# Partition of the y_d zero-fill in the GpSimd stream, from block NE to the end of the buffer

A Trainium2 kernel in raw Bass, reviewed for correctness before it was run.

## The reference

~~~python
import math
import jax, jax.numpy as jnp
from jax import lax
import numpy as np
D_MODEL = 1024
BATCH = 1
SEQ = 512
DEPTH = 1
N_Q_HEADS = 16
N_KV_HEADS = 2
HEAD_DIM = 64
Q_GROUP = N_Q_HEADS // N_KV_HEADS
WINDOW = 128
BLOCK = 128
ATTN_W = N_Q_HEADS * HEAD_DIM
KV_W = N_KV_HEADS * HEAD_DIM
N_BUCKETS = 32
MAX_DISTANCE = 128
LRU_W = D_MODEL
LRU_BLOCKS = 8
LRU_BW = LRU_W // LRU_BLOCKS
CONV_W = 4
LRU_C = 8.0
N_EXPERTS = 16
N_GROUPS = 4
EXPERTS_PER_GROUP = N_EXPERTS // N_GROUPS
TOP_K = 2
EXPERT_FF = 512
ALPHA = (2 * DEPTH) ** 0.25
BETA = (8 * DEPTH) ** -0.25
LN_EPS = 1e-5
IN_SPLITS = (ATTN_W, KV_W, KV_W, LRU_W, LRU_W, D_MODEL, D_MODEL)
IN_W = sum(IN_SPLITS)
kernel_name = "hybrid_swa_rglru_grouped_moe_deepnorm_adaln"
def _layer_norm(x, g, b):
    xf = x.astype(jnp.float32)
    mu = xf.mean(-1, keepdims=True)
    var = jnp.square(xf - mu).mean(-1, keepdims=True)
    return ((xf - mu) * lax.rsqrt(var + LN_EPS) * g + b).astype(x.dtype)
def _t5_causal_bucket(dist):
    max_exact = N_BUCKETS // 2
    d = np.maximum(dist, 0)
    df = np.maximum(d, 1).astype(np.float32)
    large = max_exact + (np.log(df / max_exact) / math.log(MAX_DISTANCE / max_exact)
                         * (N_BUCKETS - max_exact)).astype(np.int32)
    large = np.minimum(large, N_BUCKETS - 1)
    return np.where(d < max_exact, d, large).astype(np.int32)
def _sliding_window_attention(q, k, v, rel_bias, sink):
    b, s, _ = q.shape
    nb = s // BLOCK
    q = q.reshape(b, nb, BLOCK, N_KV_HEADS, Q_GROUP, HEAD_DIM)
    def band(t):
        t = t.reshape(b, nb, BLOCK, N_KV_HEADS, HEAD_DIM)
        prev = jnp.pad(t[:, :-1], ((0, 0), (1, 0), (0, 0), (0, 0), (0, 0)))
        return jnp.concatenate([prev, t], axis=2)
    kb, vb = band(k), band(v)
    logits = jnp.einsum('bnqkgd,bnskd->bnkgqs', q, kb,
                        preferred_element_type=jnp.float32) * (HEAD_DIM ** -0.5)
    qi = np.arange(BLOCK)[:, None]
    sj = np.arange(2 * BLOCK)[None, :]
    dist = qi + BLOCK - sj
    in_window = (dist >= 0) & (dist < WINDOW)
    key_valid = (np.arange(nb)[:, None] * BLOCK - BLOCK + sj) >= 0
    mask = in_window[None] & key_valid[:, None, :]
    bias = rel_bias.astype(jnp.float32)[_t5_causal_bucket(dist)]
    bias = jnp.transpose(bias, (2, 0, 1)).reshape(N_KV_HEADS, Q_GROUP, BLOCK, 2 * BLOCK)
    logits = jnp.where(mask[None, :, None, None], logits + bias, -jnp.inf)
    sink_l = sink.astype(jnp.float32).reshape(N_KV_HEADS, Q_GROUP, 1, 1)
    m = jnp.maximum(logits.max(-1, keepdims=True), sink_l)
    p = jnp.exp(logits - m)
    probs = p / (p.sum(-1, keepdims=True) + jnp.exp(sink_l - m))
    out = jnp.einsum('bnkgqs,bnskd->bnqkgd', probs.astype(v.dtype), vb)
    return out.reshape(b, s, ATTN_W)
def _rg_lru(xb, conv_w, conv_b, wa, ba, wx, bx, lam):
    b, s, w = xb.shape
    xp = jnp.pad(xb, ((0, 0), (CONV_W - 1, 0), (0, 0)))
    xc = conv_b + sum(conv_w[j] * xp[:, j:j + s] for j in range(CONV_W))
    xh = xc.reshape(b, s, LRU_BLOCKS, LRU_BW)
    r = jax.nn.sigmoid(jnp.einsum('bshi,hij->bshj', xh, wa).reshape(b, s, w) + ba)
    i = jax.nn.sigmoid(jnp.einsum('bshi,hij->bshj', xh, wx).reshape(b, s, w) + bx)
    log_a = -LRU_C * r.astype(jnp.float32) * jax.nn.softplus(-lam.astype(jnp.float32))
    a = jnp.exp(log_a)
    inp = jnp.sqrt(-jnp.expm1(2.0 * log_a)) * (i * xc).astype(jnp.float32)
    def combine(lhs, rhs):
        a1, b1 = lhs
        a2, b2 = rhs
        return a1 * a2, a2 * b1 + b2
    _, h = lax.associative_scan(combine, (a, inp), axis=1)
    return h.astype(xb.dtype)
def _grouped_moe(u, router_w, router_b, w_gate, w_up, w_down):
    b, s, d = u.shape
    t = u.reshape(b * s, d)
    logits = jnp.dot(t, router_w, preferred_element_type=jnp.float32) + router_b.astype(jnp.float32)
    scores = jax.nn.softmax(logits, axis=-1)
    grouped = scores.reshape(-1, N_GROUPS, EXPERTS_PER_GROUP)
    group_score = lax.top_k(grouped, TOP_K)[0].sum(-1)
    g_sel = jnp.argmax(group_score, axis=-1)
    in_group = jnp.take_along_axis(grouped, g_sel[:, None, None], axis=1)[:, 0]
    w_top, i_top = lax.top_k(in_group, TOP_K)
    expert_idx = g_sel[:, None] * EXPERTS_PER_GROUP + i_top
    w_top = w_top / w_top.sum(-1, keepdims=True)
    combine = jnp.sum(jax.nn.one_hot(expert_idx, N_EXPERTS, dtype=jnp.float32)
                      * w_top[..., None], axis=1)
    h = jax.nn.silu(jnp.einsum('td,edf->tef', t, w_gate)) * jnp.einsum('td,edf->tef', t, w_up)
    h = h * combine[..., None].astype(h.dtype)
    out = jnp.einsum('tef,efd->td', h, w_down)
    return out.reshape(b, s, d)
def setup_inputs(seed: int = 0) -> dict:
    key = jax.random.key(seed)
    ks = jax.random.split(key, 24)
    def nrm(k, shape, scale):
        return jax.random.normal(k, shape, jnp.float32) * scale
    x = nrm(ks[0], (BATCH, SEQ, D_MODEL), 1.0)
    c = nrm(ks[1], (BATCH, D_MODEL), 1.0)
    ada_w = nrm(ks[2], (DEPTH, D_MODEL, 6 * D_MODEL), D_MODEL ** -0.5)
    ada_b = nrm(ks[3], (DEPTH, 6 * D_MODEL), 0.02)
    w_in = nrm(ks[4], (DEPTH, D_MODEL, IN_W), D_MODEL ** -0.5)
    v_lo = ATTN_W + KV_W
    w_in = w_in.at[:, :, v_lo:v_lo + KV_W].multiply(BETA)
    attn_sink = nrm(ks[5], (DEPTH, N_Q_HEADS), 0.5)
    rel_bias = nrm(ks[6], (N_BUCKETS, N_Q_HEADS), 0.5)
    conv_w = nrm(ks[7], (DEPTH, CONV_W, LRU_W), CONV_W ** -0.5)
    conv_b = nrm(ks[8], (DEPTH, LRU_W), 0.02)
    lru_wa = nrm(ks[9], (DEPTH, LRU_BLOCKS, LRU_BW, LRU_BW), LRU_BW ** -0.5)
    lru_ba = nrm(ks[10], (DEPTH, LRU_W), 0.02)
    lru_wx = nrm(ks[11], (DEPTH, LRU_BLOCKS, LRU_BW, LRU_BW), LRU_BW ** -0.5)
    lru_bx = nrm(ks[12], (DEPTH, LRU_W), 0.02)
    a_c = jax.random.uniform(ks[13], (DEPTH, LRU_W), jnp.float32, minval=0.9, maxval=0.999)
    a0 = a_c ** (1.0 / LRU_C)
    lru_lambda = jnp.log(a0) - jnp.log1p(-a0)
    w_out = nrm(ks[14], (DEPTH, D_MODEL, D_MODEL), D_MODEL ** -0.5 * BETA)
    ln1_g = 1.0 + nrm(ks[15], (DEPTH, D_MODEL), 0.02)
    ln1_b = nrm(ks[16], (DEPTH, D_MODEL), 0.02)
    router_w = nrm(ks[17], (D_MODEL, N_EXPERTS), D_MODEL ** -0.5)
    router_b = nrm(ks[18], (N_EXPERTS,), 0.01)
    moe_w_gate = nrm(ks[19], (DEPTH, N_EXPERTS, D_MODEL, EXPERT_FF), D_MODEL ** -0.5)
    moe_w_up = nrm(ks[20], (DEPTH, N_EXPERTS, D_MODEL, EXPERT_FF), D_MODEL ** -0.5)
    moe_w_down = nrm(ks[21], (DEPTH, N_EXPERTS, EXPERT_FF, D_MODEL), EXPERT_FF ** -0.5 * BETA)
    ln2_g = 1.0 + nrm(ks[22], (DEPTH, D_MODEL), 0.02)
    ln2_b = nrm(ks[23], (DEPTH, D_MODEL), 0.02)
    return {"x": x, "c": c, "ada_w": ada_w, "ada_b": ada_b, "w_in": w_in,
            "attn_sink": attn_sink, "rel_bias": rel_bias, "conv_w": conv_w, "conv_b": conv_b,
            "lru_wa": lru_wa, "lru_ba": lru_ba, "lru_wx": lru_wx, "lru_bx": lru_bx,
            "lru_lambda": lru_lambda, "w_out": w_out, "ln1_g": ln1_g, "ln1_b": ln1_b,
            "router_w": router_w, "router_b": router_b, "moe_w_gate": moe_w_gate,
            "moe_w_up": moe_w_up, "moe_w_down": moe_w_down, "ln2_g": ln2_g, "ln2_b": ln2_b}
def reference(x, c, ada_w, ada_b, w_in, attn_sink, rel_bias, conv_w, conv_b,
              lru_wa, lru_ba, lru_wx, lru_bx, lru_lambda, w_out, ln1_g, ln1_b,
              router_w, router_b, moe_w_gate, moe_w_up, moe_w_down, ln2_g, ln2_b):
    split_at = np.cumsum(IN_SPLITS)[:-1].tolist()
    c_act = jax.nn.silu(c)
    for l in range(DEPTH):
        mod = (c_act @ ada_w[l] + ada_b[l])[:, None, :]
        shift1, scale1, gate1, shift2, scale2, gate2 = jnp.split(mod, 6, axis=-1)
        u = x * (1.0 + scale1) + shift1
        q, k, v, lru_x, lru_gate, gate_a, gate_b = jnp.split(u @ w_in[l], split_at, axis=-1)
        y_a = _sliding_window_attention(q, k, v, rel_bias, attn_sink[l])
        y_b = _rg_lru(lru_x, conv_w[l], conv_b[l], lru_wa[l], lru_ba[l], lru_wx[l], lru_bx[l],
                      lru_lambda[l]) * jax.nn.gelu(lru_gate)
        y = jax.nn.sigmoid(gate_a) * y_a + jax.nn.sigmoid(gate_b) * y_b
        x = _layer_norm(ALPHA * x + gate1 * (y @ w_out[l]), ln1_g[l], ln1_b[l])
        u = x * (1.0 + scale2) + shift2
        f = _grouped_moe(u, router_w, router_b, moe_w_gate[l], moe_w_up[l], moe_w_down[l])
        x = _layer_norm(ALPHA * x + gate2 * f, ln2_g[l], ln2_b[l])
    return x
_drawn_inputs = setup_inputs
def setup_inputs(seed=0):
    import zlib
    import numpy as np
    out = dict(_drawn_inputs(seed))
    spreads = {}
    factors = {'attn_sink': 21.858,
     'lru_ba': 22.091,
     'lru_bx': 15.055,
     'ln2_g': 22.672,
     'ln2_b': 23.321,
     'router_b': 4.851,
     'rel_bias': 3.096}
    for name, (base, spread) in spreads.items():
        noise = np.random.default_rng([zlib.crc32(name.encode()), seed]).standard_normal(out[name].shape)
        drawn = base * np.exp(spread * noise) if base else spread * noise
        out[name] = __import__('jax').numpy.asarray(drawn.astype(out[name].dtype))
    for name, factor in factors.items():
        out[name] = (out[name] * factor).astype(out[name].dtype)
    return out
~~~

## The kernel before

This version failed with a data race:

~~~text
RaceCondition: Single-core race (core 0)
WRITE(y_d) without proper synchronization with prior op WRITE(y_d) that updates y_zero to 128, but this WRITE only waited on y_zero >= 0. Both are SDMA packets (numbered per (queue, engine) ring, over the whole run, in the order their producers registered them): prior is packets on SWDGE queue 0 (qPoolDynamic) engines 0,1,2,3,4,5,6,7,8,9,10,11,12,13,14,15 (#40 on engine 0); current is packets on SWDGE queue 0 (qPoolDynamic) engines 0,1,2,3,4,5,6,7,8,9,10,11,12,13,14,15 (#41 on engine 0): the two DMAs spray these bytes over their engines differently (or the simulator does not know which engine  [cut]
Prior Instruction I-614 :  PL DMACopy out=[dt.float32@y_d_set+1441792:[[1024, 128], [1, 1024]]] in=[dt.float32@zrow_124_set:[[1024, 128], [1, 1024]]] queue=qPoolDynamic mode=Copy oob_is_err=True cce_op=AluOpType.bypass single_packet=False ant_dge_precooked=False  update:S[y_zero]+=16
Current Instruction I-615 :  PL DMACopy out=[dt.float32@y_d_set+1540096:[[1024, 128], [1, 1024]]] in=[dt.float32@zrow_124_set:[[1024, 128], [1, 1024]]] queue=qPoolDynamic mode=Copy oob_is_err=True cce_op=AluOpType.bypass single_packet=False ant_dge_precooked=False  update:S[y_zero]+=16
~~~

Parts that the change does not touch are left out, as marked.

~~~python
import math
from contextlib import ExitStack
import numpy as np
import concourse.bass as bass
from concourse import mybir
ALU = mybir.AluOpType
ACT = mybir.ActivationFunctionType
AX = mybir.AxisListType
F32 = mybir.dt.float32
F32R = mybir.dt.float32r
I32 = mybir.dt.int32
U32 = mybir.dt.uint32
P = 128
D = 1024
KT = D // P
T = 512
NT = T // P
NQ, HD = 16, 64
WIN = 128
NBUCKET, MAXDIST = 32, 128
NE, GRP, EPG = 16, 4, 4
FF = 512
FT = FF // P
ALPHA = 2 ** 0.25
EPS = 1e-5
LRU_C = 8.0
MASKED = -1e30
COL_Q, COL_K, COL_V, COL_LX = 0, 1024, 1152, 1280
COL_LG, COL_GA, COL_GB = 2304, 3328, 4352
TILES = ([("k", 0, COL_K), ("v", 0, COL_V)]
# ... lines 31 to 35 left out
NPROJ = len(TILES)
AT = {(kind, i): s for s, (kind, i, _) in enumerate(TILES)}
NSLOT = NPROJ + 1
SPLITS = ([[s + 2] for s in range(39)] + [[41, 42], [43, 44], [45, 46], [47, 48], [49]])
NU = 16
START = [13 + (3 * n) // 2 for n in range(NU)]
UNIT_AT = {s: n for n, s in enumerate(START)}
# ... lines 43 to 45 left out
SUB = 32
NOVER = 31
NBLK = NE + NOVER
TCOL = NBLK + 5
NSLOTS = 3
C_ID, C_LOW, C_HOT, C_TOK, C_EXP, C_LT, C_GT, C_COLG, C_SEL, C_END = 0, 128, 256, 640, 644, 660, 676, 692, 693, 709
C_IOTA, C_ROW, C_FLIP = C_END, C_END + 64, C_END + 64 + P
FIRST, MORE, LAST, NUM = 0, NE, 2 * NE, 3 * NE
def constants():
# ... lines 55 to 74 left out
    c[:, C_SEL:C_SEL + NE] = np.arange(P)[:, None] % 32 == np.arange(NE)[None]
    c[:, C_COLG] = np.arange(P) // SUB
    c[:, C_IOTA:C_IOTA + 64] = np.arange(64)
    c[:, C_FLIP:C_FLIP + P] = np.eye(P)[::-1]
    c[:, C_ROW:C_ROW + P] = np.arange(P) % SUB
    return c
def hybrid_layer(nc, x, c, ada_w, ada_b, w_in, attn_sink, rel_bias, conv_w, conv_b, lru_wa, lru_ba,
                 lru_wx, lru_bx, lru_lambda, w_out, ln1_g, ln1_b, router_w, router_b, moe_w_gate,
                 moe_w_up, moe_w_down, ln2_g, ln2_b, consts, out):
    def dram(name, shape, dt=F32):
        return nc.dram_tensor(name, shape, dt, kind="Internal").ap()
    bias_vec_d = dram("bias_vec_d", [NQ, 384])
    mod_d = dram("mod_d", [2, 4, 512])
    u2_d = dram("u2_d", [T, D])
    y_d = dram("y_d", [(NBLK + 4) * SUB, D])
    ctx = ExitStack()
    with ctx:
# ... lines 92 to 102 left out
        KB = 1024
        R_S = region(5 * KB + 768)
        R_A = region(16 * KB)
        R_B = region(16 * KB)
        R_W = region(36 * KB)
        R_Q = region(16 * KB)
        R_U = region(32 * KB)
        R_Y = region(16 * KB)
        R_Z = region(32 * KB)
        R_T = region(38 * KB)
# ... lines 113 to 202 left out
        ln1row, _ = at(R_T + 12 * KB, "ln1row", [P, 2, 512])
        zrow, _ = at(R_Z, "zrow", [P, D])
        woh, wol = [], []
        for k in range(KT):
# ... lines 207 to 259 left out
            wgu.append([at(homes[m], f"w{'gu'[m]}{i}", [P, KT, FF])[0] for m in range(2)])
            wdn.append(at(homes[2], f"wd{i}", [P, FT, D])[0])
        assert R_Z + 32 * KB == R_T and R_B + 16 * KB == R_W
        o = R_T + 16 * KB
        xring = []
        for i in range(2):
            t_, o = at(o, f"xring{i}", [P, 256])
            xring.append(t_)
        xgs, o = at(o, "xgs", [P, 256])
        xs, o = at(o, "xs", [P, 2, 4, SUB])
        hsil, o = at(o, "hsil", [P, 256])
        h_sb, o = at(o, "h_sb", [P, 256])
        hT, o = at(o, "hT", [P, 2, 2, SUB])
        ysb = [at(R_W + 32 * KB + KB * i, f"ysb{i}", [P, 256])[0] for i in range(4)]
        gate2r, o = at(o, "gate2r", [P, D])
        g1r, o = at(o, "g1r", [P, D])
        b1r, o = at(o, "b1r", [P, D])
        assert o <= R_T + 38 * KB
        g2r, _ = at(R_A + 8 * KB, "g2r", [P, D])
        be2r, _ = at(R_A + 12 * KB, "be2r", [P, D])
        fsum = small("fsum", [P, NT, 3])
        fin = [[at(home + 4 * KB * i, f"fin{i}{j}", [P, D])[0] for j, home in enumerate((R_Q, R_U + 16 * KB, R_Y))]
               for i in range(NT)]
        psum = ctx.enter_context(nc.psum_tensor("psum", [P, 8, 512], F32))
        bank = [psum[:, i, :] for i in range(8)]
        scores = psum[:, 2:4, :].rearrange("p a (b s) -> p a b s", b=2)
        ptps = psum[:, 4:6, :].rearrange("p a (b h q) -> p a b h q", b=2, h=2)
        XB = (1, 2, 3, 5)
        def sem(name):
            return ctx.enter_context(nc.semaphore(name))
        const_in, param_in, small_in = (sem(n) for n in ("const_in", "param_in", "small_in"))
        x_in = [sem(f"x_in{c}") for c in range(2)]
        ada1_sem = [sem(f"ada1_in{j}") for j in range(8)]
        ada2_sem = [sem(f"ada2_in{j}") for j in range(A2_BUFS)]
        raw_in = [sem(f"raw_in{i}") for i in range(3)]
        gu_in = [[sem(f"gu_in{i}_{half}") for half in range(2)] for i in range(NSLOTS)]
        dn_in = [sem(f"dn_in{i}") for i in range(NSLOTS)]
        gath = [sem(f"gath{i}") for i in range(2)]
        iota_in = sem("iota_in")
        bias_dma, bias_in0, bias_in1, flip_in = sem("bias_dma"), sem("bias_in0"), sem("bias_in1"), sem("flip_in")
        late_in = sem("late_in")
        bias_in = [bias_in0, bias_in1]
        lruw_in, mod2_out, rows_in, x1_in = (sem(n) for n in ("lruw_in", "mod2_out", "rows_in", "x1_in"))
        ln1_in = sem("ln1_in")
        u2_st = [sem(f"u2_st{i}") for i in range(2)]
        y_st = [sem(f"y_st{i}") for i in range(4)]
        out_st = sem("out_st")
        fgather = [sem(f"fgather{i}") for i in range(NT)]
        names = """setup_done pcol_ps bvec_ps xT_ps u_even u_odd mod1_ps mod1_sb u_hi u_lo split_hi split_lo proj_ps evac
            pcol_sb exp_small dve_order c_done bvec_sb conv_done lr_ps li_ps er_done ti_done
            ix_done ta_done m2_done sqrt_done h_done sc_ps mod1_row logit_done exp_done pt_ps pt_sb o_ps pn_done
            ya_done sq_done g_arg g_tanh gelu_done yb_done y_done y_hi y_lo ada2_used
            mod2_raw mod2_row wout_ps ln_sqrt_in ln_sqrt x1_done u2_done u2T_ps u2T_sb part_ps part_sb logits_ps
            rt_exp_in rt_exp m_done pos_ps ctrl_done pool_went pe_went y_zero z_done idx_ready onehots idx_ps
            fin_a fin_z fin_s fin_sqrt xT_m_ps xgs_rdy xs_rdy gu_ps silu_done h_done_m
            hT_ps hT_sb d_ps y_ev fin_n fin_out v_ps v_sb idn_done pool_in t_done""".split()
        S = {n: sem(n) for n in names}
        block = ctx.enter_context(nc.Block())
        w_in_v = w_in[0].rearrange("(k p) n -> p k n", p=P)
        ada_v = ada_w[0].rearrange("(p j) n -> p j n", j=8)
        wg_v = moe_w_gate[0].rearrange("e (p k) f -> e p k f", p=P)
        wu_v = moe_w_up[0].rearrange("e (p k) f -> e p k f", p=P)
        wd_v = moe_w_down[0].rearrange("e (a p c) n -> e p a c n", p=P, c=2)
        u2_g = u2_d.rearrange("t (j n) -> (t j) n", j=4)
        y_v = y_d.rearrange("r (g n) -> g r n", g=4)
        def load_gate_up(sp, e, slot, half):
            ks = slice(4 * half, 4 * half + 4)
            for m, v in enumerate((wg_v, wu_v)):
                sp.dma_start(wgu[slot][m][:, ks, :], v[e][:, ks, :]).then_inc(gu_in[slot][half], 16)
        def load_down(sp, e, slot):
            for half in range(2):
                sp.dma_start(wdn[slot][:, 2 * half:2 * half + 2, :], wd_v[e][:, half, :, :]).then_inc(dn_in[slot], 16)
        @block.sync
        def _(sp):
            for j in range(8):
                sp.dma_start(ada1[:, j, :], ada_v[:, j, 0:2 * D]).then_inc(ada1_sem[j], 16)
            x_v = x[0].rearrange("(t p) n -> p t n", p=P)
            for q in range(2):
                sp.dma_start(x_sb[:, :, 512 * q:512 * q + 512], x_v[:, :, 512 * q:512 * q + 512]).then_inc(x_in[q], 16)
            def load_tile(t):
                if t >= 3:
                    sp.wait_ge(S["split_lo"], t - 2)
                if t < NPROJ:
                    col = TILES[t][2]
                    sp.dma_start(raw[t % 3][:, :].rearrange("p (k n) -> p k n", k=KT),
                                 w_in_v[:, :, col:col + P]).then_inc(raw_in[t % 3], 16)
                else:
                    k = t - NPROJ
                    sp.dma_start(raw[t % 3][:, :], w_out[0, k * P:(k + 1) * P, :]).then_inc(raw_in[t % 3], 16)
            for t in range(3):
                load_tile(t)
            sp.wait_ge(S["bvec_sb"], 1)
            sp.dma_start(bias_vec_d, bvec[:, :]).then_inc(bias_dma, 16)
            sp.wait_ge(bias_dma, 16)
            def load_bias(hg):
                if hg >= 2:
                    sp.wait_ge(S["logit_done"], 4 * (hg - 1))
                for par in range(2):
                    src = bass.AP(bias_vec_d.tensor, (4 * hg + par) * 384, [[1, P], [2 * 384, 2], [1, 256]])
                    sp.dma_start(bias[hg % 2][:, par, :, :], src).then_inc(bias_in[hg % 2], 16)
            sp.wait_ge(S["mod1_ps"], 8)
            sp.dma_start(wax[:, 0, :, :], lru_wa[0].rearrange("h i j -> i h j")).then_inc(lruw_in, 16)
            sp.dma_start(wax[:, 1, :, :], lru_wx[0].rearrange("h i j -> i h j")).then_inc(lruw_in, 16)
            for t in range(3, NPROJ + KT):
                load_tile(t)
                if t == 10:
                    load_bias(0)
                if t == START[4] - 3:
                    sp.wait_ge(S["mod2_row"], 2)
                    load_bias(1)
                if t == START[8] - 1:
                    load_bias(2)
                if t == START[12] - 1:
                    load_bias(3)
                if t == 17:
                    for h in range(2):
                        sp.wait_ge(S["mod2_row"], h + 1)
                        for g in range(4):
                            sp.dma_start(mod_d[h, g:g + 1, :], mod2row[32 * g:32 * g + 1, h, :]).then_inc(mod2_out, 16)
            sp.wait_ge(mod2_out, 16 * 8)
            mod_flat = mod_d.rearrange("h g n -> (h g n)")
            def row_of(i):
                return mod_flat[i * D:(i + 1) * D].partition_broadcast(P)
            sp.wait_ge(S["proj_ps"], NPROJ - 2)
            sp.dma_start(gate1r[:, :], row_of(0)).then_inc(rows_in, 16)
            sp.wait_ge(S["proj_ps"], NPROJ)
            for t in range(NT):
                sp.dma_start(x1[:, t, :], x[0, t * P:(t + 1) * P, :]).then_inc(x1_in, 16)
                if t == 0:
                    sp.dma_start(a2r[:, :], row_of(3)).then_inc(rows_in, 16)
                    sp.dma_start(b2r[:, :], row_of(1)).then_inc(rows_in, 16)
            sp.wait_ge(S["y_lo"], KT)
            load_gate_up(sp, 0, 0, 0)
            load_gate_up(sp, 0, 0, 1)
            load_down(sp, 0, 0)
            sp.wait_ge(S["wout_ps"], 2 * NT)
            sp.dma_start(iota[:, :], consts[:, C_IOTA:C_IOTA + 64 + P]).then_inc(iota_in, 16)
            sp.dma_start(gate2r[:, :], row_of(2)).then_inc(rows_in, 16)
            load_gate_up(sp, 1, 1, 0)
            load_gate_up(sp, 1, 1, 1)
            load_down(sp, 1, 1)
            sp.wait_ge(S["u2_done"], NT)
            for q in u2_st:
                sp.wait_ge(q, 16 * NT // 2)
            sp.wait_ge(S["logits_ps"], NT)
            sp.dma_start(g1r[:, :], ln1_g[0].partition_broadcast(P)).then_inc(ln1_in, 16)
            sp.dma_start(b1r[:, :], ln1_b[0].partition_broadcast(P)).then_inc(ln1_in, 16)
            load_gate_up(sp, 2, 2, 0)
            load_gate_up(sp, 2, 2, 1)
            load_down(sp, 2, 2)
            sp.wait_ge(S["ctrl_done"], 1)
            sp.wait_ge(S["idx_ps"], 1)
            sp.dma_start(g2r[:, :], ln2_g[0].partition_broadcast(P)).then_inc(rows_in, 16)
            sp.dma_start(be2r[:, :], ln2_b[0].partition_broadcast(P)).then_inc(rows_in, 16)
            def refill(e, slot, last):
                sp.wait_ge(S["gu_ps"], last + 1)
                load_gate_up(sp, e, slot, 0)
                load_gate_up(sp, e, slot, 1)
                sp.wait_ge(S["d_ps"], last + 1)
                load_down(sp, e, slot)
            with sp.Fori(1, 5) as trip:
                for slot in range(NSLOTS):
                    last = sp.value_load(ctrl[0:1, bass.ds(3 * trip + (LAST + slot - 3), 1)], min_val=0, max_val=NBLK - 1)
                    refill(3 * trip + slot, slot, last)
            last = sp.value_load(ctrl[0:1, LAST + 12:LAST + 13], min_val=0, max_val=NBLK - 1)
            refill(15, 0, last)
            for t in range(NT):
                sp.wait_ge(S["fin_out"], t + 1)
                sp.dma_start(out[0, t * P:(t + 1) * P, :], fin[t][0][:, :]).then_inc(out_st, 16)
            sp.wait_ge(out_st, 16 * NT)
        @block.gpsimd
        def _(pool):
            pool.dma_start(rbs[0:NBUCKET, :], rel_bias).then_inc(S["pool_in"], 16)
            pool.dma_start(sinkt[:, :], attn_sink[0].partition_broadcast(P)).then_inc(S["pool_in"], 16)
            pool.wait_ge(S["u_lo"], 1)
            pool.dma_start(flip[:, :], consts[:, C_FLIP:C_FLIP + P]).then_inc(flip_in, 16)
            for n in range(NA2):
                j, half = n // 2, n % 2
                if n == A2_BUFS:
                    for h in range(2):
                        for g in range(4):
                            lo_ = 2 * D + (4 * h + g) * 512
                            gg = (g + 2 * h) % 4
                            pool.dma_start(adab2[32 * gg:32 * gg + 32, h, :],
                                           ada_b[0, lo_:lo_ + 512].partition_broadcast(32)).then_inc(late_in, 16)
                    for h, v in enumerate((ln1_g, ln1_b)):
                        for g in range(2):
                            pool.dma_start(ln1row[64 + 32 * g:96 + 32 * g, h, :],
                                           v[0, g * 512:(g + 1) * 512].partition_broadcast(32)).then_inc(late_in, 16)
                    pool.dma_start(rw[:, :, 0:NE], router_w.rearrange("(p k) e -> p k e", p=P)).then_inc(late_in, 16)
                    pool.dma_start(rbr[:, :], router_b.rearrange("(a e) -> a e", a=1)).then_inc(late_in, 16)
                if n >= A2_BUFS:
                    pool.wait_ge(S["ada2_used"], n - A2_BUFS + 1)
                pool.dma_start(ada2[n % A2_BUFS][:, :], ada_v[:, j, (2 + 2 * half) * D:(4 + 2 * half) * D])\
                    .then_inc(ada2_sem[n % A2_BUFS], 16)
            pool.wait_ge(S["ada2_used"], NA2)
            pool.memset(zrow[:, :], 0.0).then_inc(S["z_done"], 1)
            pool.wait_ge(S["z_done"], 1)
            for n in range(7):
                pool.dma_start(y_d[(NE + 4 * n) * SUB:(NE + 4 * n) * SUB + P, :], zrow[:, :]).then_inc(S["y_zero"], 16)
            for at_ in (NBLK - 3, NBLK):
                pool.dma_start(y_d[at_ * SUB:(at_ + 4) * SUB, :], zrow[:, :]).then_inc(S["y_zero"], 16)
            pool.wait_ge(S["y_zero"], 16 * 9)
            for q in u2_st:
                pool.wait_ge(q, 16 * NT // 2)
            pool.wait_ge(S["idx_ready"], 1)
            def gather(par):
                pool.indirect_dma_start(xring[par][:, :], None, u2_g,
                                        bass.IndirectOffsetOnAxis(ap=idn[par][:, 0:1], axis=0)).then_inc(gath[par], 16)
            for par in range(2):
                pool.tensor_copy(idn[par][:, :], idx[:, par:par + 1]).then_inc(S["idn_done"], 1)
                pool.wait_ge(S["idn_done"], par + 1)
                gather(par)
            pool.wait_ge(S["ctrl_done"], 1)
            nblk = pool.value_load(ctrl[0:1, NUM:NUM + 1], min_val=NE, max_val=NBLK)
            with pool.Fori(0, nblk + 1, 2) as b:
                for par in range(2):
                    pool.wait_ge(gath[par], b * 8 + 16)
                    pool.wait_ge(S["xT_m_ps"], b + (par + 1))
                    pool.sem_inc(S["pool_went"], 1)
                    pool.tensor_copy(xgs[:, :], xring[par][:, :]).then_inc(S["xgs_rdy"], 1)
                    pool.tensor_copy(idn[par][:, :], idx[:, bass.ds(b + (par + 2), 1)]).then_inc(S["idn_done"], 1)
                    pool.wait_ge(S["xgs_rdy"], b + (par + 1))
                    pool.wait_ge(S["idn_done"], b + (par + 3))
                    pool.sem_inc(S["pool_went"], 1)
                    gather(par)
            for q in y_st:
                pool.wait_ge(q, ((nblk + 3) // 4) * 16 + 16)
            pool.sem_inc(S["pool_went"], 1)
            pool.wait_ge(S["x1_done"], NT)
            for t in range(NT):
                for r in range(2):
                    pool.indirect_dma_start(fin[t][1 + r][:, :], None, y_d,
                                            bass.IndirectOffsetOnAxis(ap=yrow[:, r, t:t + 1], axis=0)).then_inc(fgather[t], 16)
        @block.scalar
        def _(act):
            A = act.activation
            act.dma_start(ccol[:, :], c[0].rearrange("(p j) -> p j", j=8)).then_inc(small_in, 16)
            act.dma_start(cst[:, :], consts[:, 0:C_END]).then_inc(const_in, 16)
            for j, (a, b) in enumerate(((conv_w[0].rearrange("j (k p) -> (j k) p", p=P), 32),
                                        (conv_b[0].rearrange("(k p) -> k p", p=P), 8),
                                        (lru_ba[0].rearrange("(k p) -> k p", p=P), 8),
                                        (lru_bx[0].rearrange("(k p) -> k p", p=P), 8),
                                        (lru_lambda[0].rearrange("(k p) -> k p", p=P), 8))):
                r = (0, 32, 40, 48, 56)[j]
                act.dma_start(prm[r:r + b, :], a).then_inc(param_in, 16)
            for g in range(4):
                act.dma_start(adab1[32 * g:32 * g + 32, :], ada_b[0, g * 512:(g + 1) * 512].partition_broadcast(32))\
                    .then_inc(param_in, 16)
            act.wait_ge(small_in, 16)
            A(tiny[:, 0, :], ccol[:, :], ACT.Exp, scale=-1.0).then_inc(S["exp_small"], 1)
            act.wait_ge(S["pcol_ps"], 1)
            A(pcol[:, :], bank[7][:, 0:64], ACT.Copy).then_inc(S["pcol_sb"], 1)
            act.wait_ge(S["dve_order"], 2)
            A(tiny[:, 1, :], tiny[:, 1, :], ACT.Exp).then_inc(S["exp_small"], 1)
            act.wait_ge(S["bvec_ps"], 1)
            A(bvec[:, :], psum[0:16, 6, 0:384], ACT.Copy).then_inc(S["bvec_sb"], 1)
            def split(t):
                act.wait_ge(raw_in[t % 3], 16 * (t // 3 + 1))
                if t < NPROJ:
                    if t >= 3:
                        act.wait_ge(S["proj_ps"], t - 2)
                        act.wait_ge(S["split_lo"], t - 2)
                    A(whi[t % 3][:, :, :], raw[t % 3][:, :].rearrange("p (k n) -> p k n", k=KT), ACT.Copy)\
                        .then_inc(S["split_hi"], 1)
                else:
                    k = t - NPROJ
                    act.wait_ge(mod2_out, 16 * 8)
                    act.wait_ge(S["y_zero"], 16 * 9)
                    if k >= 4:
                        act.wait_ge(S["o_ps"], NU)
                        act.wait_ge(S["gelu_done"], KT)
                    A(woh[k][:, :], raw[t % 3][:, :], ACT.Copy).then_inc(S["split_hi"], 1)
            act.wait_ge(S["mod1_sb"], 2)
            for k in range(KT):
                bias_, scale_ = mod1[:, k:k + 1], mod1[:, 8 + k:9 + k]
                if k % 2 == 1:
                    act.wait_ge(S["u_odd"], k // 2 + 1)
                    A(uh[:, k, :], uT[:, k, :], ACT.Copy).then_inc(S["u_hi"], 1)
                else:
                    act.wait_ge(S["xT_ps"], k + 1)
                    A(uh[:, k, :], bank[XB[k % 4]], ACT.Identity, bias=bias_, scale=scale_).then_inc(S["u_hi"], 1)
                    A(uT[:, k, :], bank[XB[k % 4]], ACT.Identity, bias=bias_, scale=scale_).then_inc(S["u_even"], 1)
                if k == 1:
                    split(0)
            split(1)
            def evacuate(s):
                kind, i, _ = TILES[s]
                b = bank[s % 2]
                act.wait_ge(S["proj_ps"], s + 1)
                if kind == "k":
                    A(kk[1][:, :], b, ACT.Copy).then_inc(S["evac"], 1)
                elif kind == "v":
                    A(tt[0][:, :], b, ACT.Copy).then_inc(S["evac"], 1)
                elif kind == "lx":
                    if i >= 1:
                        act.wait_ge(S["conv_done"], i)
                    A(xpad[:, 3:3 + T], b, ACT.Copy).then_inc(S["evac"], 1)
                elif kind == "q":
                    A(q_sb[:, i, :], b, ACT.Copy, scale=HD ** -0.5).then_inc(S["evac"], 1)
                elif kind == "lg":
                    if i >= 2:
                        act.wait_ge(S["gelu_done"], i - 1)
                    A(gt[i % 2][:, :], b, ACT.Square).then_inc(S["sq_done"], 1)
                    A(xg[i % 2][:, :], b, ACT.Copy).then_inc(S["evac"], 1)
                elif kind == "gb":
                    act.wait_ge(S["gelu_done"], min(KT, KT - 1 + i))
                    if i >= 2:
                        act.wait_ge(S["yb_done"], i - 1)
                    A(gt[i % 2][:, :], b, ACT.Tanh, scale=0.5).then_inc(S["evac"], 1)
                else:
                    act.wait_ge(S["yb_done"], min(KT, KT - 1 + i))
                    if i >= 2:
                        act.wait_ge(S["y_done"], i - 1)
                    A(gt[i % 2][:, :], b, ACT.Tanh, scale=0.5).then_inc(S["evac"], 1)
            for s in range(NPROJ + 2):
                if 1 <= s <= NPROJ:
                    evacuate(s - 1)
                n = UNIT_AT.get(s - 3)
                if n is not None:
                    act.wait_ge(S["pt_ps"], n + 1)
                    if n >= 1:
                        act.wait_ge(S["o_ps"], n)
                    if n % 4 == 0:
                        A(ptb[:, :, :, 0, :], ptps[:, :, :, 0, :], ACT.Copy).then_inc(S["pt_sb"], 1)
                    else:
                        A(ptb[:, :, :, :, :], ptps[:, :, :, :, :], ACT.Copy).then_inc(S["pt_sb"], 1)
                i = s - 5
                if 0 <= i < KT:
                    act.wait_ge(S["lr_ps"], i + 1)
                    A(dec[:, i, :], bank[6], ACT.Sigmoid, bias=pcol[:, 40 + i:41 + i]).then_inc(S["er_done"], 1)
                for t in SPLITS[s]:
                    split(t)
                i = s - 5
                if 0 <= i < KT:
                    act.wait_ge(S["li_ps"], i + 1)
                    A(ix[:, i, :], bank[7], ACT.Sigmoid, bias=pcol[:, 48 + i:49 + i]).then_inc(S["ti_done"], 1)
                    act.wait_ge(S["er_done"], i + 1)
                    A(yb[:, i, :], dec[:, i, :], ACT.Tanh, scale=k8[:, i:i + 1]).then_inc(S["t_done"], 1)
                if s == 13:
                    act.wait_ge(S["t_done"], KT)
                    for i in range(KT):
                        A(dec[:, i, :], dec[:, i, :], ACT.Exp, scale=nk8[:, i:i + 1]).then_inc(S["ta_done"], 1)
                if s == 17:
                    act.wait_ge(S["m2_done"], KT)
                    A(yb[:, :, :], yb[:, :, :], ACT.Sqrt).then_inc(S["sqrt_done"], 1)
                if s in (6, 8):
                    h = 1 if s == 6 else 0
                    act.wait_ge(S["v_ps"], 5 - h)
                    A(kk[h][:, :], bank[4 + h], ACT.Copy).then_inc(S["v_sb"], 1)
                if s == 6:
                    act.wait_ge(S["v_ps"], 3)
                    A(vv[:, :, :], bank[4].rearrange("p (t n) -> p t n", t=NT), ACT.Copy).then_inc(S["v_sb"], 1)
                if s == 4:
                    act.wait_ge(S["v_ps"], 1)
                    A(kk[0][:, :], bank[4], ACT.Copy).then_inc(S["v_sb"], 1)
                    act.wait_ge(S["v_ps"], 2)
                    A(tt[0][:, :], bank[5], ACT.Copy).then_inc(S["v_sb"], 1)
                n = UNIT_AT.get(s - 4)
                if n is not None:
                    hg, blk_ = n // 4, n % 4
                    act.wait_ge(S["o_ps"], n + 1)
                    A(q_sb[:, 2 * hg:2 * hg + 2, blk_ * P:(blk_ + 1) * P],
                      bank[6][:, 0:256].rearrange("p (i q) -> p i q", i=2), ACT.Copy).then_inc(S["ya_done"], 1)
                i = s - (AT["lg", 0] + 1)
                if 0 <= i < KT:
                    act.wait_ge(S["g_arg"], i + 1)
                    A(gt[i % 2][:, :], gt[i % 2][:, :], ACT.Tanh, scale=math.sqrt(2 / math.pi)).then_inc(S["g_tanh"], 1)
                n = UNIT_AT.get(s - 1)
                if n is not None:
                    act.wait_ge(S["logit_done"], n + 1)
                    hi = P if n % 4 == 0 else 256
                    for a in range(2):
                        for b in range(2):
                            v = ssb[n % 2][:, a, b, 0:hi]
                            A(v, v, ACT.Exp, bias=negm[:, n % 4, 2 * a + b:2 * a + b + 1],
                              accum_out=rsum[:, n % 4, 2 * a + b:2 * a + b + 1]).then_inc(S["exp_done"], 1)
                    A(sm[:, n % 4, :], sm[:, n % 4, :], ACT.Exp).then_inc(S["exp_done"], 1)
                i = s - (AT["ga", 0] + 2)
                if 0 <= i < KT:
                    act.wait_ge(S["y_done"], i + 1)
                    A(yh[:, i, :], q_sb[:, i, :], ACT.Copy).then_inc(S["y_hi"], 1)
            def ln_sqrt(t):
                act.wait_ge(S["ln_sqrt_in"], t + 1)
                A(rstd[:, t:t + 1], aggr[:, t, 1:2], ACT.Sqrt, bias=epst[:, 0:1]).then_inc(S["ln_sqrt"], 1)
            def store_u2(t):
                act.wait_ge(S["u2_done"], t + 1)
                act.dma_start(u2_d[t * P:(t + 1) * P, :], u2[t % 2][:, :]).then_inc(u2_st[t % 2], 16)
            def u2_columns(t):
                if t >= 2:
                    act.wait_ge(S["part_ps"], t - 1)
                for half in range(2):
                    act.wait_ge(S["u2T_ps"], 2 * t + half + 1)
                    A(u2T[t % 2][:, 4 * half:4 * half + 4, :], bank[4 + half].rearrange("p (k n) -> p k n", k=4), ACT.Copy)\
                        .then_inc(S["u2T_sb"], 1)
            def logit_parts(t):
                act.wait_ge(S["part_ps"], t + 1)
                if t >= 1:
                    act.wait_ge(S["logits_ps"], t)
                A(lgT[:, :], bank[6][:, 128:256], ACT.Copy).then_inc(S["part_sb"], 1)
            ln_sqrt(0)
            store_u2(0)
# ... lines 662 to 689 left out
            def y_out(b, q, stored):
# ... lines 691 to 693 left out
                act.wait_ge(S["y_ev"], b + 2)
                act.dma_start(y_v[:, bass.ds(b * SUB, SUB), :], ysb[q][:, :]).then_inc(y_st[q], 16)
            x_columns(0)
            for b in range(4):
# ... lines 698 to 701 left out
            act.wait_ge(S["ctrl_done"], 1)
            nblk = act.value_load(ctrl[0:1, NUM:NUM + 1], min_val=NE, max_val=NBLK)
            with act.Fori(4, nblk, 4) as b:
                for j in range(4):
# ... lines 706 to 732 left out
        def _(dve):
            V = nc.vector
# ... lines 735 to 1000 left out
            dve.wait_ge(S["dve_order"], k_cnt)
            k_ovc = mark(V.tensor_scalar(cntq[:, :], cnt[:, :], 1.0 / SUB, None, ALU.mult))
            chain(V.tensor_tensor(t128[:, :, :, :], r2[:, :, :, :], pos[:, :, :].unsqueeze(1).to_broadcast(two), ALU.mult))
            dve.wait_ge(iota_in, 16)
# ... lines 1005 to 1011 left out
            dve.wait_ge(S["dve_order"], k_pr)
            k_wb = mark(V.tensor_scalar(prq[:, :, :], pr[:, :, :], 1.0 / SUB, None, ALU.mult))
            dve.wait_ge(S["dve_order"], k_ovc)
            k_ovi = mark(V.tensor_tensor_scan(ovi[:, :], ones[:, 0:NE], ovc[:, :], 0.0, ALU.mult, ALU.add))
# ... lines 1016 to 1027 left out
            dve.wait_ge(S["dve_order"], k_wb)
            k_pr = mark(V.scalar_tensor_tensor(pr[:, :, :], wb[:, :, :], -float(SUB), pr[:, :, :], ALU.mult, ALU.add))
            dve.wait_ge(S["dve_order"], k_first)
            k_fr = of_choice(fr[:, :, :], first.unsqueeze(1).unsqueeze(1).to_broadcast(two))
# ... lines 1032 to 1045 left out
            V.tensor_scalar(idx[:, :], bank[7][:, 128:128 + TCOL], 4.0, cst[:, C_COLG:C_COLG + 1], ALU.mult, ALU.add)\
                .then_inc(S["idx_ready"], 1)
            chain(V.tensor_scalar(yrf[:, :, :], fr[:, :, :], float(SUB), None, ALU.mult))
            chain(V.tensor_tensor(yrf[:, :, :], yrf[:, :, :], pr[:, :, :], ALU.add))
            chain(V.tensor_copy(yrow[:, :, :], yrf[:, :, :]))
# ... lines 1051 to 1066 left out
            for b in range(1, NT):
                h_columns(b - 1)
                settle(b)
                gate_times_up(b)
            nblk = dve.value_load(ctrl[0:1, NUM:NUM + 1], min_val=NE, max_val=NBLK)
            with dve.Fori(NT, nblk) as b:
                h_columns(b - 1)
# ... lines 1074 to 1096 left out
        def _(pe):
# ... lines 1098 to 1342 left out
            with pe.Fori(0, 5) as trip:
                for n, (slot, prev) in enumerate(((1, 0), (2, 1), (0, 2))):
                    first = pe.value_load(ctrl[0:1, bass.ds(3 * trip + (FIRST + n + 1), 1)], min_val=1, max_val=NBLK - 1)
                    more = pe.value_load(ctrl[0:1, bass.ds(3 * trip + (MORE + n + 1), 1)], min_val=0, max_val=NOVER)
                    landed = trip * 32 + (64 if slot == 0 else 32)
# ... lines 1348 to 1351 left out
                    more_blocks(first, more, slot, landed)
            nblk = pe.value_load(ctrl[0:1, NUM:NUM + 1], min_val=NE, max_val=NBLK)
            h_transpose(nblk - 1)
            down(nblk - 1, 0, 32 * 6)
# ... lines 1356 to 1358 left out
_INS = ["x", "c", "ada_w", "ada_b", "w_in", "attn_sink", "rel_bias", "conv_w", "conv_b", "lru_wa", "lru_ba",
        "lru_wx", "lru_bx", "lru_lambda", "w_out", "ln1_g", "ln1_b", "router_w", "router_b", "moe_w_gate",
        "moe_w_up", "moe_w_down", "ln2_g", "ln2_b"]
def kernel(**inputs):
# ... lines 1363 to 1366 left out
    for name in _INS + ["consts"]:
        a = constants() if name == "consts" else np.ascontiguousarray(inputs[name])
        arrays[f"in_{name}_dram"] = a
        args.append(nc.dram_tensor(f"in_{name}_dram", a.shape, mybir.dt.from_np(a.dtype), kind="ExternalInput").ap())
    out = nc.dram_tensor("out_0_dram", (1, T, D), F32, kind="ExternalOutput").ap()
# ... lines 1372 to 1375 left out
~~~

## The change

The expert output buffer `y_d` holds `NBLK + 4` blocks of 32 rows, and the blocks past the first `NE` are cleared before the expert loop, whose length depends on the routing. The clear is nine DMAs from one zeroed SBUF tile, all counted on `y_zero`. The tail is now cut into a four-block piece and a three-block piece, so the nine DMAs tile blocks 16 to 50 exactly once. The semaphore total of `16 * 9` and its two waiters stay as they were.

~~~diff
--- before.py
+++ after.py
@@ -456,10 +456,10 @@
             pool.memset(zrow[:, :], 0.0).then_inc(S["z_done"], 1)
             pool.wait_ge(S["z_done"], 1)
             for n in range(7):
                 pool.dma_start(y_d[(NE + 4 * n) * SUB:(NE + 4 * n) * SUB + P, :], zrow[:, :]).then_inc(S["y_zero"], 16)
-            for at_ in (NBLK - 3, NBLK):
-                pool.dma_start(y_d[at_ * SUB:(at_ + 4) * SUB, :], zrow[:, :]).then_inc(S["y_zero"], 16)
+            for b, n in ((NBLK - 3, 4), (NBLK + 1, 3)):
+                pool.dma_start(y_d[b * SUB:(b + n) * SUB, :], zrow[0:n * SUB, :]).then_inc(S["y_zero"], 16)
             pool.wait_ge(S["y_zero"], 16 * 9)
             for q in u2_st:
                 pool.wait_ge(q, 16 * NT // 2)
             pool.wait_ge(S["idx_ready"], 1)
~~~

## The check

The check is the build for the chip, then a run in the instruction-level simulator with its race detector on. The run must end, and the outputs must be finite and agree with the reference within bounds. The ways it can end:

A. it passes
B. a data race: two accesses to the same memory (SBUF, PSUM or DRAM) that nothing orders, a PSUM bank conflict among them
C. a semaphore race: a wait that different increments can meet, or an increment or clear that is not ordered with a wait and can change what the wait sees
D. deadlock or hang: instructions wait on each other for ever, whether the build finds the cycle, the simulator stops, or the run times out
E. NaN or inf turns up in an output or on the way
F. wrong values: finite, but they differ from the reference by more than the check allows
G. a read of memory that was never written or still holds another tile's data, or an access out of bounds
H. the build refuses the kernel: no space, an operand or instruction that the hardware rules do not allow, or a check of the builder such as low-precision accumulation
I. the chip stops the program with an error

## The review, before the run

**Zero-fill ranges (the reported race).** `NE` is 16, `NBLK` is 47 and `SUB` is 32, so `y_d` has 51 blocks, or 1632 rows. The loop `for n in range(7)` clears blocks 16–19 up to 40–43. The old tail cleared 44–47 and then 47–50, so block 47 was written twice with no wait between. The reported element offsets 1441792 and 1540096 are blocks 44 and 47.

The new pairs are `(NBLK - 3, 4)`, blocks 44–47, and `(NBLK + 1, 3)`, blocks 48–50. These are rows 1408–1535 and 1536–1631. No row is named twice, none is skipped, and the last row is the last row of the buffer.

**Shapes.** For n = 4 both sides are [128, 1024]. For n = 3 the destination is [96, 1024] and `zrow[0:n * SUB, :]` is 96 partitions from partition 0. Both are plain fp32 copies. The memset covers all 128 partitions, so no unwritten byte is read.

**Count on `y_zero`.** Seven plus two DMAs give 144. The Trainium skill's DMA page says that a software-generated DMA posts its increment from all 16 engines whatever its shape, so the 96-row piece still adds 16. Both waiters, `pool.wait_ge(S["y_zero"], 16 * 9)` and the same wait in ACT's `split`, ask for the full total. No partial count is used while several DMAs are in flight.

**`zrow` lifetime.** `pool.wait_ge(S["ada2_used"], NA2)` precedes the memset, and `z_done` orders the memset before the DMAs. ACT waits for 144 before each `woh` copy, which protects the tile from reuse in that region. The `wol` allocation is not shown; its producer presumably needs `woh` first. The change does not alter these orders.

**Later writers and readers of `y_d`.** `y_out` is issued by ACT, which passed the 144 wait in `split(NPROJ)` before the expert phase. Its stores therefore follow every zero write. The final gathers are issued by GpSimd after its own 144 wait and after `pool.wait_ge(q, ((nblk + 3) // 4) * 16 + 16)` on all four `y_st` semaphores.

**Deadlock.** The zero-fill depends only on `ada2_used`. ACT first waits for it at the `w_out` tiles, late in its stream, while `mod2_row` is already awaited around tile 17. No new cycle arises.

**Gather ring.** Each `gath[par]` gains 16 per trip, and the wait `b * 8 + 16` with b in steps of two matches. Index columns reach at most 49 at `nblk` = 47, within `TCOL` = 52. `idn[par]` is rewritten only after the previous gather of that parity has landed.

**Weight refills.** `refill` waits for `gu_ps` and `d_ps` at `last + 1` before overwriting a slot, and each slot has its own semaphores.

**Numerics.** The old overlap wrote zeros over zeros, so the intended values are unchanged.

**Least trusted place.** The body of `y_out` and the ACT tail are largely hidden. The `y_st` wait asks for `ceil(nblk / 4) + 1` increments of 16 per ring slot. If all of them were stores to consecutive new blocks, `nblk` of 45 to 47 would mean 52 stores into 51 blocks. A lag in the pipeline or a different first store could account for the difference, but the shown code does not settle it. A repeated tail block would be another write race. The earlier run stopped at the zero-fill, so it gives no evidence about the expert phase that follows.

The specific fault is closed by arithmetic and nothing visible replaces it. The remaining risk lies in code that had not yet run under the detector.

Chances: A 0.64, B 0.13, C 0.05, D 0.04, E 0.02, F 0.06, G 0.03, H 0.02, I 0.01.

Forecast: A.

## The result

The version passed the check. It also gave the right result on a Trainium2 chip.

## Why

**The two tail pieces are disjoint.** `y_d` has `NBLK + 4` = 51 blocks of 32 rows. The loop `for n in range(7)` covers blocks 16 to 43. The pair `(NBLK - 3, 4)` covers blocks 44 to 47 (rows 1408–1535), and `(NBLK + 1, 3)` covers blocks 48 to 50 (rows 1536–1631).

No two of the nine DMAs share a row, so they need no order among themselves. That matters because nothing waits between them: GpSimd's only wait on `y_zero`, `pool.wait_ge(S["y_zero"], 16 * 9)`, comes after the last.

**The earlier run decides the cause.** Its second tail piece began at `NBLK` = 47, inside the first piece. The message names offsets 1441792 and 1540096, which divided by 1024 are rows 1408 and 1504. Both transfers are 128 rows long, so rows 1504–1535 were written twice while the later DMA "only waited on y_zero >= 0". Issue from the same GpSimd queue did not order them. Only these lines changed, and the new version passes.

**Both ends of the tail are exact.** Keeping four blocks from block 48 would have ended at row 1664, 32 rows beyond the buffer. Three blocks from `NBLK` would have stayed inside, but would have written block 47 twice and left block 50 unwritten. `zrow[0:n * SUB, :]` keeps the source at 96 rows, to match the shorter destination.

**The semaphore total is unchanged.** Seven plus two DMAs add 144, and both waiters ask for `16 * 9`. Splitting the tail differently, into three DMAs say, without changing those waits would have let them pass before all the data had landed. Dropping one DMA would have stopped both waiters for ever. The Trainium skill's page "DMA: Bandwidth & Descriptors" says that the full increment of 16 arrives whatever the transfer shape, so 96 rows count like 128.

**The zeros come before the results.** Blocks cleared here can later be targets of `act.dma_start(y_v[:, bass.ds(b * SUB, SUB), :], ysb[q][:, :])`. ACT issues that store after its own `act.wait_ge(S["y_zero"], 16 * 9)` in `split`, which comes earlier in its stream. GpSimd's own wait for the same total also stands before it gathers the experts' input rows. With no order between them a late zero could replace an expert's output.

**The zero tile is clean and stays in place.** `pool.memset(zrow[:, :], 0.0)` fills all 128 partitions, and `pool.wait_ge(S["z_done"], 1)` holds the DMAs until it finishes. The same ACT wait stands before every copy into `woh[k]`.

**The final reads come after the stores.** The gathers from `y_d` follow `pool.wait_ge(q, ((nblk + 3) // 4) * 16 + 16)` on all four `y_st` semaphores. The run ended, so all four `y_st` semaphores did reach that count for the block number that the inputs produced.

**What is not settled.** `nblk` is read at run time, and the result does not state its value. The pass covers only the block counts that the checked inputs gave. Whether the tail stores stay inside 51 blocks for `nblk` of 45 to 47 is not shown. Whether the old overlap would have changed any value is also not run; both writers carried zeros from the same tile.

## On a chip

The chip run gave the right result, but it would say little about the repaired overlap, since by the code both writers carried zeros and any order gives the same bytes. The Trainium skill's page "DMA: Bandwidth & Descriptors" says that two DMAs through the same engine are not ordered, so for overlaps of this kind the race detector and the address arithmetic are the stronger evidence.

## The review in hindsight

The review was right, and the deciding step was turning the reported offsets into blocks: "The reported element offsets 1441792 and 1540096 are blocks 44 and 47." From there it listed the new ranges, checked that the last row is the last row of the buffer, and recounted the total at 144 against both waiters.

It also saw that the earlier run had stopped at the zero-fill and so said nothing for the expert phase. That made 0.64 for a pass a fair figure.

One step was loose. In the doubtful place it wrote "A repeated tail block would be another write race." A block stored twice races only if nothing orders the two stores, and a wait on the first store's `y_st` between them could do so. The worry was about `nblk` of 45 to 47; the result does not say whether such a count occurred, so the pass neither confirms nor removes it.

## What to carry to other kernels

When a buffer is cleared in several DMAs with one wait at the end, list each piece's first and last row and check that the pieces neither overlap, leave a gap nor pass the end; sharing one queue does not order them. Two unordered writes of the same value are still a race to the detector. When pieces are recut, recount the increments against every waiter, including those on other engines.
